# A change to a kernel

A Trainium2 kernel in raw Bass. Each change is traced through the code before it is run; then its result is given, and at the end why.

## The inputs

From the reference program:

~~~python
D_MODEL = 1024
BATCH = 1
SEQ = 256
DEPTH = 2
D_FF = 2816
RET_HEADS = 4
RET_QK_DIM = 128
RET_V_DIM = 128
RET_CHUNK = 128
MLA_HEADS = 8
MLA_NOPE = 64
MLA_ROPE = 32
MLA_V = 64
Q_LORA = 256
KV_LORA = 128
Q_BLOCK = 128
ROPE_THETA = 10000.0
EPS = 1e-6
RET_Q_W = RET_HEADS * RET_QK_DIM
RET_V_W = RET_HEADS * RET_V_DIM
IN_SPLITS = [RET_Q_W, RET_Q_W, RET_V_W, RET_V_W, Q_LORA, KV_LORA, MLA_ROPE]
IN_WIDTH = sum(IN_SPLITS)
IN_OFFSETS = list(np.cumsum(IN_SPLITS)[:-1])
MIX_WIDTH = RET_HEADS * RET_V_DIM + MLA_HEADS * MLA_V
DEPTH_2 = 1
GRID_W = 64
ATTN_HEADS = 8
ATTN_KV_HEADS = 2
GQA_GROUP = ATTN_HEADS // ATTN_KV_HEADS
HEAD_DIM = 64
ROPE_AXIS_DIM = HEAD_DIM // 2
HGRN_HEADS = 4
HGRN_DK = 128
HGRN_DV = 128
HGRN_CHUNK = 32
HGRN_SCALE = HGRN_DK ** -0.5
N_GROUPS = 4
EXPERTS_PER_GROUP = 8
N_EXPERTS = N_GROUPS * EXPERTS_PER_GROUP
TOP_K = 2
D_EXPERT = 512
ATTN_Q_W = ATTN_HEADS * HEAD_DIM
ATTN_KV_W = ATTN_KV_HEADS * HEAD_DIM
HGRN_K_W = HGRN_HEADS * HGRN_DK
def setup_inputs(seed=0):
    out = dict(first_inputs(seed))
    for name, value in second_inputs(seed + 1).items():
        if name != "x":
            out[name + "_2"] = value
    return out
def setup_inputs(seed=0):
    import zlib
    import numpy as np
    out = dict(_drawn_inputs(seed))
    spreads = {}
    factors = {'ret_head_norm': 3.318,
     'q_lat_norm': 7.483,
     'kv_lat_norm': 6.282,
     'qn_nope': 5.081,
     'qn_rope': 8.0,
     'kn_nope': 8.0,
     'kn_rope': 8.0,
     'g_mix_2': 3.902,
     'q_norm_2': 8.0,
     'k_norm_2': 8.0,
     'hgrn_norm_2': 18.97,
     'lb_fwd_2': 3.49,
     'lb_bwd_2': 3.903,
     'b_router_group_2': 30.456,
     'b_router_expert_2': 64.0,
     'g_ffn_2': 8.0,
     'w_router_group_2': 3.465,
     'w_router_expert_2': 3.402,
     'w_exp_gate_2': 3.228,
     'w_exp_up_2': 3.019,
     'w_exp_down_2': 3.013}
    for name, (base, spread) in spreads.items():
        noise = np.random.default_rng([zlib.crc32(name.encode()), seed]).standard_normal(out[name].shape)
        drawn = base * np.exp(spread * noise) if base else spread * noise
        out[name] = __import__('jax').numpy.asarray(drawn.astype(out[name].dtype))
    for name, factor in factors.items():
        out[name] = (out[name] * factor).astype(out[name].dtype)
    return out
~~~

## The kernel

This version passes the check below. Parts that the changes do not touch are left out, as marked.

~~~python
import math
from contextlib import ExitStack
import numpy as np
import concourse.bass as bass
from concourse import mybir
ACT = mybir.ActivationFunctionType
ALU = mybir.AluOpType
F32 = mybir.dt.float32
F32R = mybir.dt.float32r
I32 = mybir.dt.int32
AX = mybir.AxisListType.X
P = 128
D = 1024
S = 256
T = S // P
KC = D // P
# ... lines 17 to 32 left out
GH, GD, GC = 4, 128, 32
# ... lines 34 to 37 left out
NG, EG, NE, FE = 4, 8, 32, 512
BS = 32
Q = P // BS
MAXB = 2 * S // BS + NE
FK = FE // P
LOGITS = NG + NE
RING = 3
NORMS = ("ffn1_norm", "mix_norm", "ffn2_norm", "ffn1_norm", "mix_norm", "ffn2_norm", "g_mix_2", "g_ffn_2")
def constants():
# ... lines 47 to 62 left out
    p, k = np.arange(P)[:, None], np.arange(MAXB + 1)[None, :]
    slots = p % BS + BS * k
    ids = np.arange(NE)[None, :]
    parts = [ids - 64, BS * k, slots, BS * np.arange(1, S // BS)[None, :], ids]
    route = np.concatenate([np.broadcast_to(w, (P, w.shape[1])) for w in parts], axis=1).astype(np.float32)
    before = np.triu(np.ones((P, P)), 1)
# ... lines 69 to 74 left out
def program(nc, a, out, stages):
    with ExitStack() as ctx:
# ... lines 77 to 87 left out
        x = at("x", [P, T, D], 96)
        xn = at("xn", [P, T, D], 104)
        hboth = at("hboth", [P, KC, 2, S], 112, F32R)
        hhi, hlo = hboth[:, :, 0, :], hboth[:, :, 1, :]
        gain = at("gain", [P, D], 128)
# ... lines 93 to 185 left out
        expert_dn = [at(f"expert_dn{e}", [P, FK, D], kb + 32) for e, kb in enumerate((0, 48, 142))]
        hcol = at("hcol", [P, KC, S], 112)
        sink = at("sink", [P, D], 132)
        logits = at("logits", [P, T, LOGITS], 120)
        pick = at("pick", [P, T, 2, NE], 121)
        both = at("both", [P, T, NE], 122)
        place = at("place", [P, T, 2, NE], 122.25)
        e8 = at("e8", [P, T, NE], 122.75)
        g4 = at("g4", [P, T, 6, NG], 123)
        x8 = at("x8", [P, T, 6, EG], 123.25)
        blocks = at("blocks", [P, 3, NE], 123.75)
        fcum = at("fcum", [P, NE + 1], 125)
        cum = at("cum", [P, NE + 1], 124.25, I32)
        one = at("one", [P, T, 12], 124.5)
        diag = at("diag", [P, 8, P], 126)
        y_sb = at("y_sb", [P, D // Q], 136)
# ... lines 202 to 205 left out
        e_hidT = at("e_hidT", [P, FK, BS], 190.5)
# ... lines 207 to 211 left out
        route = at("route", [P, 2 * NE + 2 * (MAXB + 1) + S // BS - 1], 192.5)
# ... lines 213 to 216 left out
        rel = at("rel", [P, 2 * T, MAXB + 1], 202.25)
# ... lines 218 to 231 left out
        consts_loaded = sem("consts_loaded")
# ... lines 233 to 256 left out
        x_ready = sem("x_ready")
        squares_ready = sem("squares_ready")
        xn_ready = sem("xn_ready")
# ... lines 260 to 340 left out
        stored = sem("stored")
# ... lines 342 to 352 left out
        gu_landed = [sem(f"gu_landed{e}") for e in range(RING)]
        gu_rest_landed = [sem(f"gu_rest_landed{e}") for e in range(RING)]
        gu_half_done = sem("gu_half_done")
        down_landed = [sem(f"down_landed{e}") for e in range(RING)]
# ... lines 357 to 372 left out
        plan = []
        b0, m0 = 0, SLOTS - 1
        moe = stages[-1][0] == "moe"
        for st in stages[:-1] if moe else stages:
# ... lines 377 to 387 left out
        def layer(st):
            return 0 if st[0] in ("mix2", "moe") else st[1]
# ... lines 390 to 467 left out
            return (b // 2 + 1) * 16 + r * 16
        block = ctx.enter_context(nc.Block())
        @block.sync
        def _(sp):
            sp.dma_start(ident[:], a["ident"]).then_inc(x_loaded, 16)
            sp.dma_start(x[:, 0, :], a["x"][0, 0:P, :]).then_inc(x_loaded, 16)
            sp.dma_start(x[:, 1, :], a["x"][0, P:S, :]).then_inc(rest_loaded, 16)
            sp.dma_start(gcols[:], a["gcols"]).then_inc(rest_loaded, 16)
            def load_constants():
                sp.dma_start(decay[:], a["decay"]).then_inc(consts_loaded, 16)
                sp.dma_start(causal[:], a["causal"]).then_inc(consts_loaded, 16)
            def ffn_batch(i, par, cols, wait):
                _, l, n = plan[i][0]
                wg, wu, wd = (a[f"ffn{n}_w_{w}"] for w in ("gate", "up", "down"))
                for j in range(3):
                    if wait is not None:
                        sp.wait_ge(lo_ready, wait[j])
                    if j < 2:
                        src = (wg, wu)[j][l, :, bass.ds(cols * 2 * P, 2 * P)].rearrange("(k p) f -> p k f", p=P)
                        dst = raw[:, par, j, :].rearrange("p (k f) -> p k f", f=2 * P)
                    else:
                        src = wd[l, bass.ds(cols * 2 * P, 2 * P), :].rearrange("(h p) n -> p h n", p=P)
                        dst = raw[:, par, j, :].rearrange("p (h n) -> p h n", n=D)
                    sp.dma_start(dst, src).then_inc(raw_landed[par][j], 16)
            def mid_batch(i, k, wait):
                par = (plan[i][1] + k) % 2
                for j in range(3):
                    if wait is not None:
                        sp.wait_ge(lo_ready, wait[j])
                    src, n = (mid_jobs(plan[i][0][1]) if plan[i][0][0] == "mid" else mix2_jobs())[3 * k + j]
                    dst = raw[:, par, j, 0:2 * n]
                    if len(src.shape) == 3:
                        dst = dst.rearrange("p (k n) -> p k n", n=src.shape[2])
                    if len(src.shape) == 4:
                        dst = dst.rearrange("p (c k n) -> p c k n", c=src.shape[1], n=src.shape[3])
                    sp.dma_start(dst, src).then_inc(raw_landed[par][j], 16)
            for i, (st, b, m) in enumerate(plan):
                before = [None if i == 0 else last_use(i - 1, batches(i - 1) - 2 + k) for k in range(2)]
                if st[0] == "ffn":
                    for k in range(2):
                        ffn_batch(i, (b + k) % 2, k, before[k])
                        if i == k == 0:
                            load_constants()
                    ffn_batch(i, b % 2, 2, last_use(i, 0))
                    with sp.Fori(0, 4) as r:
                        for k in range(2):
                            ffn_batch(i, (b + 3 + k) % 2, r * 2 + (3 + k), [w + r * 12 for w in last_use(i, k + 1)])
                else:
                    for k in range(batches(i)):
# ... lines 517 to 523 stand in the diff
                sp.wait_ge(gu_half_done, used)
                sp.dma_start(dst[:, 0:n], src[:, 0:n]).then_inc(gu_landed[j], 16)
                sp.wait_ge(gu_done, used)
# ... lines 527 to 533 stand in the diff
                def piece(job):
                    n = 3 * ((b + job // 3) % 2) + job % 3
                    sp.wait_ge(lo_ready, mid_pos(last, job, 1) + 1)
                    t, name, o, done = (expert_gu[0], "exp_gu", n, gu_landed[0]) if n < 4 else (expert_dn[0], "exp_dn", n - 4, down_landed[0])
                    dst = t[:].rearrange("p k q n -> p (k q n)") if n < 4 else t[:].rearrange("p k n -> p (k n)")
                    c = slice(o * 2 * HALF, (o + 1) * 2 * HALF)
                    sp.dma_start(dst[:, c], a[name][0, :, c]).then_inc(
                        done if o == 0 else gu_rest_landed[0] if n == 2 else consts_loaded, 16)
                def down_part(e, j):
                    src = a["exp_dn"][e:e + 1, :, :].rearrange("e p n -> p (e n)")
                    sp.dma_start(expert_dn[j][:].rearrange("p k n -> p (k n)"), src).then_inc(down_landed[j], 16)
                def gate_up_part(e, j):
                    src = a["exp_gu"][e:e + 1, :, :].rearrange("e p n -> p (e n)")
                    dst = expert_gu[j][:].rearrange("p k q n -> p (k q n)")
                    n = KC * Q * P
                    for half, landed in enumerate((gu_landed, gu_rest_landed)):
                        c = slice(half * n, (half + 1) * n)
                        sp.dma_start(dst[:, c], src[:, c]).then_inc(landed[j], 16)
                jobs = 3 * batches(last)
                piece(jobs - 6)
                sp.wait_ge(yt_ready, 4)
                down_part(2, 2)
                for job in range(jobs - 5, jobs - 1):
                    piece(job)
                sp.wait_ge(yt_ready, 8)
                gate_up_part(2, 2)
                piece(jobs - 1)
                sp.wait_ge(x_ready, 4 * last + 4)
                gate_up_part(1, 1)
                down_part(1, 1)
                sp.wait_ge(cum_ready, 1)
                with sp.Fori(0, NE // RING - 1) as r:
                    for j in range(RING):
# ... lines 567 to 581 stand in the diff
        def _(gp):
            last_mid = None
            means = [0]
            r = small[:, 3, :]
            def rsqrt(w, y=r, c0=0):
                means[0] += 1
                gp.wait_ge(mean_ready, means[0])
                nc.gpsimd.tensor_tensor(y[:, 0:w], small[:, 1, c0:c0 + w], minus_half[:, 0:w], ALU.pow).then_inc(root_ready, 1)
            gp.dma_start(pos_i[:], a["positions"]).then_inc(tables_loaded, 16)
            gp.dma_start(freq[:], a["freq"]).then_inc(tables_loaded, 16)
            nc.gpsimd.memset(hboth[:, 0, :, :].bitcast(F32), 1.0)
            nc.gpsimd.memset(minus_half[:], -0.5).then_inc(fills_ready, 1)
            gp.wait_ge(fills_ready, 1)
            for i, (st, b, m) in enumerate(plan):
                if st[0] == "mix2":
                    gp.wait_ge(x_ready, 4 * (i - 1))
                    for dst, src in [(axial[:], a["axial"]), (lb_in[:], a["lb_cols"]), (carry[:], a["carry"]), (reach[:], a["reach"]),
                                     (g_hn[:], a["hgrn_norm_2"][0:1, :].broadcast_to([P, GD])),
                                     (g_64[:, 0, :], a["q_norm_2"][0:1, :].broadcast_to([P, AD])),
                                     (g_64[:, 1, :], a["k_norm_2"][0:1, :].broadcast_to([P, AD]))]:
                        gp.dma_start(dst, src).then_inc(m2_loaded, 16)
                    for d in range(2):
                        nc.gpsimd.memset(g_aT[d][:], 0.0).then_inc(fills_ready, 1)
                    nc.gpsimd.memset(one_col[:, 0:1], 1.0)
                    nc.gpsimd.memset(one_col[:, 1:2], math.log(0.5 * GD ** -0.5)).then_inc(fills_ready, 1)
                    gp.wait_ge(m2_loaded, 112)
                    for e in range(2):
                        weights = g_64[:, e, :].rearrange("p (o d s) -> p o d s", o=1, s=2)
                        for c, (o, k) in enumerate([(0, 0), (1, 1), (1, 0), (0, 1)]):
                            nc.gpsimd.tensor_tensor(g_tab[:, :, e, c, :], axial[:, o, :, :],
                                                    weights[:, :, :, k].broadcast_to([P, T, AD // 2]), ALU.mult).then_inc(qtab_ready, 1)
                    rsqrt(T, nr[:, 0, :])
                    rsqrt(T * GH)
                if st[0] == "ffn":
                    rsqrt(T, nr[:, 0, :])
                if st[0] == "mid":
                    if last_mid is not None:
                        gp.wait_ge(x_ready, 4 * last_mid + 4)
                    last_mid = i
                    l = st[1]
                    for dst, src in [
                        (g_ret[:], a["ret_head_norm"][l:l + 1].rearrange("a h d -> a (h d)")),
                        (g_lat[:, 0:S], a["q_lat_norm"][l:l + 1, :]), (g_lat[:, S:LAT], a["kv_lat_norm"][l:l + 1, :]),
                        (g_q[:], a["qn_rope"][l:l + 1, :]), (g_k[:], a["kn_rope"][l:l + 1, :]),
                    ]:
                        gp.dma_start(dst, src.broadcast_to([P, dst.shape[1]])).then_inc(mgain_loaded, 16)
                    for o, name in enumerate(("qn_nope", "kn_nope")):
                        gp.dma_start(gkq[0:NOPE, o:o + 1], a[name][l:l + 1, :].rearrange("o d -> d o")).then_inc(mgain_loaded, 16)
# ... lines 630 to 657 left out
            if moe:
                gp.wait_ge(msc_ready, MH * kinds("mid") + 8)
                for dst, src in [
                    (w_router[:], a["router"]),
                    (b_router[:, 0:NG], a["b_router_group_2"][0:1, :].broadcast_to([P, NG])),
                    (b_router[:, NG:], a["b_router_expert_2"][0:1, :].broadcast_to([P, NE])),
# ... lines 664 to 667 left out
                gp.dma_start(gain[:], a["g_ffn_2"][0:1, :].broadcast_to([P, D])).then_inc(tables_loaded, 16)
                rsqrt(T, nr[:, 0, :])
        @block.scalar
        def _(act):
# ... lines 672 to 684 left out
            def norm_square(i, t):
                act.wait_ge(x_ready, 4 * i + 2 * t - 2) if i else act.wait_ge(rest_loaded if t else x_loaded, 32)
# ... lines 687 to 695 left out
            def ffn(i):
# ... lines 697 to 701 left out
                def window(c, o, r, last=False):
# ... lines 703 to 711 left out
                    for j in range(2):
                        split_hi(plan[i + 1][0] if last else st, (b + k + 1) % 2, batch_value(b + k + 1, r),
# ... lines 714 to 721 left out
                for o in (20, 21):
                    window(o, o, 0, last=True)
# ... lines 724 to 853 left out
            def mixer2(i):
# ... lines 855 to 872 left out
                def factors(d):
# ... lines 874 to 879 left out
                    last = GC - 1 if d == 0 else 0
                    nc.scalar.activation(dec[:, d, :, :], g_l[d][:].rearrange("p h (n c) -> p h n c", c=GC)[:, :, :, last],
# ... lines 882 to 991 left out
                splits(46)
                turned_weights(2)
                splits(47)
                turned_weights(3)
                splits(48)
                for g in range(2):
                    high(2 + g, 2 * g, 2 * g + 2, slice(0, S), bank[2 + g])
                splits(50)
                for c in range(2):
                    for t in range(T):
                        high(4 + 2 * c + t, 4 - 4 * c, 8 - 4 * c, slice(t * P, (t + 1) * P), bank[4 + 2 * c + t])
                    splits((53, 59)[c])
            def experts(i):
                n = turned(i)
                for t in range(T):
                    act.wait_ge(x_ready, 4 * i + 2 * t - 2)
                    if t:
                        act.wait_ge(squares_ready, 2 * i + 1)
                    nc.scalar.activation(sink[:], x[:, t, :], ACT.Square, accum_out=small[:, 0, t:t + 1]).then_inc(squares_ready, 1)
                    for h in range(2 if t == 0 else 1):
                        act.wait_ge(tr_ready, n + 2 * t + h + 1)
                        nc.scalar.activation(hcol[:, 4 * h:4 * h + 4, t * P:(t + 1) * P],
                                             TR[2 * t + h][:].rearrange("p (k c) -> p k c", c=P), ACT.Copy).then_inc(hhi_ready, 1)
                act.wait_ge(logits_done, 1)
                nc.scalar.activation(logitsT[0:LOGITS, 0:P], bank[6][0:LOGITS, 0:P], ACT.Copy).then_inc(logits_copied, 1)
                act.wait_ge(root_ready, roots_by(i) + 1)
                act.wait_ge(xn_ready, T)
                for t in range(T):
                    nc.scalar.activation(xn[:, t, :], xn[:, t, :], ACT.Identity, scale=nr[:, 0, t:t + 1]).then_inc(xn_ready, 1)
                act.wait_ge(expin_ready, 1)
                nc.scalar.activation(g4[:, :, 1, :], g4[:, :, 0, :], ACT.Exp).then_inc(expout_ready, 1)
                act.wait_ge(expin_ready, 2)
                nc.scalar.activation(x8[:, :, 1, 0:1], x8[:, :, 0, 0:1], ACT.Exp).then_inc(expout_ready, 1)
                act.wait_ge(picks_ready, 2)
                for v_ in range(2):
                    for t in range(T):
                        ins = nc.scalar.activation(diag[:, 2 * (2 + v_) + t, :], ident[:], ACT.Identity, scale=one[:, t, 10 + v_:11 + v_])
                ins.then_inc(expout_ready, 1)
                for o in range(2):
                    act.wait_ge(rows_done, o + 1)
                    nc.scalar.activation(rows4[:, 2 - 2 * o:4 - 2 * o, :].rearrange("p v c -> p (v c)"), bank[7][:],
                                         ACT.Copy).then_inc(rows_ready, 1)
                act.wait_ge(cum_ready, 1)
                total = act.value_load(cum[0:1, NE:NE + 1], min_val=NE, max_val=MAXB)
                with act.Fori(0, total) as k:
                    act.wait_ge(gu_done, k + 1)
                    nc.scalar.activation(e_th[:], bank[4][:, 0:P], ACT.Tanh, scale=0.5).then_inc(eth_ready, 1)
                    act.wait_ge(ydown_done, k + 1)
                    nc.scalar.activation(y_sb[:], bank[5][:, 0:D // Q], ACT.Copy).then_inc(y_copied, 1)
# ... lines 1041 to 1046 stand in the diff
                for (s_, n0, n1) in ((sin_r, 0, RD // 2), (sin_m, RD // 2, NF)):
                    nc.scalar.activation(s_[:], ang[:, :, n0:n1], ACT.Sin).then_inc(sines_ready, 1)
                nc.scalar.preload_act_table(ACT.Tanh)
            nc.scalar.preload_act_table(ACT.Sin)
            for i, (st, b, m) in enumerate(plan):
                norm_square(i, 0)
                if i == 0:
                    norm_square(i, 1)
                norm_columns(i)
                if i == 0:
                    first_splits(0)
                    sines()
                else:
                    norm_square(i, 1)
                {"ffn": ffn, "mid": mixer, "mix2": mixer2}[st[0]](i)
            if moe:
                experts(len(plan))
        @block.vector
        def _(dve):
            steps = [0]
            roots = [0]
            def link(*ins):
                for step in ins:
                    steps[0] += 1
                    step.then_inc(dve_step, 1)
                dve.wait_ge(dve_step, steps[0])
            def split_lo(st, par, job, half, m, slot, inc=1):
                dve.wait_ge(hi_ready, m + 1)
                src = landed_view(par, st, job, half)
                nc.vector.tensor_tensor(slot_view(wlo, slot, src), src,
                                        slot_view(whi, slot, src).bitcast(F32), ALU.subtract).then_inc(lo_ready, inc)
            def first_splits(i, part):
                st, b, m = plan[i]
                for o, (job, half) in list(enumerate([(0, 0), (1, 0), (0, 1), (1, 1)]))[part]:
                    split_lo(st, b % 2, job, half, first4(m)[o], first4(m)[o], 2 if o == 1 else 1)
            def late_split(i, job):
                st, b, m = plan[i]
                split_lo(st, b % 2, job, 1, first4(m)[2 + job], first4(m)[2 + job])
            def root(means):
                means[-1].then_inc(mean_ready, 1)
                roots[0] += 1
            def rsqrt(means, w, y):
                if w <= 8:
                    root(means)
                    dve.wait_ge(root_ready, roots[0])
                    return
                link(*means)
                h, o = small[:, 1, 0:w], small[:, 4, 32:32 + w]
# ... lines 1095 to 1110 left out
            def norm_mean(i):
                dve.wait_ge(squares_ready, 2 * i + 2)
                root([mean_eps(0, T, D)])
# ... lines 1114 to 1120 left out
            def result(i, t, h):
                if i == len(plan):
                    dve.wait_ge(y_ready, ends_of(i) + 1)
                elif plan[i][0][0] == "ffn":
                    dve.wait_ge(y_ready, ends_of(i) + 2 * t + h + 1)
                elif (t, h) == (1, 0):
# ... lines 1127 to 1130 left out
            def update_row(i, scale, t):
                for h in range(2):
                    result(i, t, h)
                    by = nr[:, scale, t:t + 1] if isinstance(scale, int) else scale
                    nc.vector.scalar_tensor_tensor(x[:, t, h * 512:(h + 1) * 512], Y[2 * t + h][:], by,
                                                   x[:, t, h * 512:(h + 1) * 512],
                                                   ALU.mult, ALU.add).then_inc(x_ready, 1)
# ... lines 1138 to 1140 left out
            def ffn(i):
# ... lines 1142 to 1145 left out
                def window(c, o, last=False):
# ... lines 1147 to 1165 left out
                    for j in range(2):
                        split_lo(plan[i + 1][0] if last else st, (b + k + 1) % 2, j, o % 2,
# ... lines 1168 to 1174 left out
                for o in (20, 21):
                    window(o, o, last=True)
# ... lines 1177 to 1366 left out
            def mixer2(i):
# ... lines 1368 to 1402 left out
                def state_exponents(d):
                    last = GC - 1 if d == 0 else 0
                    dve.wait_ge(t2_ready, 3 * d + 2)
                    nc.vector.tensor_tensor(chunks(g_z[d]), column(g_l[d], last), chunks(g_z[d]), ALU.subtract).then_inc(t2_ready, 1)
# ... lines 1407 to 1424 left out
                def states(d, part):
                    dve.wait_ge(dec2_ready, d + 1)
                    dve.wait_ge(kv2_ready, 2 * d + part + 1)
                    for s_ in range(4 * part, min(4 * part + 4, NCH - 1)):
# ... lines 1429 to 1596 left out
                if not moe:
# ... lines 1598 to 1604 left out
                for t in range(T):
                    update_row(i, 0.5, t)
                    if t == 0:
                        dve.wait_ge(x_ready, 4 * i + 2)
                        nc.vector.tensor_tensor(xn[:, 0, :], x[:, 0, :], gain[:], ALU.mult).then_inc(xn_ready, 1)
            def experts(i):
                low = route[:, 0:NE]
                c = NE
                first_slot = route[:, c:c + MAXB + 1]
                c += MAXB + 1
                slot_of = route[:, c:c + MAXB + 1]
                c += MAXB + 1
                c += S // BS - 1
                ROUNDER = 1.5 * 2.0 ** 23
                iota = route[:, c:c + NE]
# ... lines 1620 to 1631 left out
                root([mean_eps(0, T, D)])
                dve.wait_ge(logits_done, 2)
                V.tensor_copy(logitsT[0:LOGITS, P:S], bank[7][0:LOGITS, 0:P]).then_inc(logits_copied, 1)
                dve.wait_ge(x_ready, 4 * i)
                V.tensor_tensor(xn[:, 1, :], x[:, 1, :], gain[:], ALU.mult).then_inc(xn_ready, 1)
# ... lines 1637 to 1642 left out
                V.memset(cum[:, 0:1].bitcast(F32), 0.0)
# ... lines 1644 to 1676 left out
                before_me = bank[5][:, 0:T * NE].rearrange("p (t n) -> p t n", t=T)
# ... lines 1678 to 1682 left out
                link(V.tensor_scalar(blocks[:, 0, :], bank[7][:, 0:NE], 1.0, (BS - 1) / 2, ALU.max, ALU.add))
                link(V.tensor_scalar(blocks[:, 1, :], blocks[:, 0, :], 1.0 / BS, ROUNDER, ALU.mult, ALU.add))
                link(V.tensor_tensor_scan(fcum[:, 1:NE + 1], blocks[:, 1, :], blocks[:, 2, :], 0.0, ALU.add, ALU.subtract))
                V.tensor_copy(cum[:, 1:NE + 1], fcum[:, 1:NE + 1]).then_inc(cum_ready, 1)
                first_block = fcum[:, 0:NE].rearrange("p (o n) -> p o n", o=1).broadcast_to([P, T, NE])
                link(V.scalar_tensor_tensor(e8[:], first_block, float(BS), bank[5][:, 0:T * NE].rearrange("p (t n) -> p t n", t=T),
                                            ALU.mult, ALU.add))
                link(V.tensor_tensor(place[:], pick[:], e8[:].rearrange("p t (o n) -> p t o n", o=1).broadcast_to([P, T, 2, NE]), ALU.mult))
                link(V.tensor_reduce(one[:, :, 2:4], place[:], AX, ALU.add))
                link(V.tensor_tensor(rel[:].rearrange("p (t e) m -> p t e m", e=2),
                                     one[:, :, 2:4].rearrange("p t (e o) -> p t e o", o=1).broadcast_to([P, T, 2, MAXB + 1]),
                                     first_slot.rearrange("p (a o m) -> p a o m", a=1, o=1).broadcast_to([P, T, 2, MAXB + 1]), ALU.subtract))
# ... lines 1695 to 1700 left out
                def slots_to_columns(value_):
                    dve.wait_ge(gathered, value_)
                    V.transpose(h_e[:].rearrange("p k s -> p (k s)"), bank[6][:, 0:D // Q]).then_inc(he_ready, 1)
# ... lines 1704 to 1709 left out
                total = dve.value_load(cum[0:1, NE:NE + 1], min_val=NE, max_val=MAXB)
# ... lines 1711 to 1725 left out
                for t in range(T):
                    dve.wait_ge(y_ready, ends_of(i) + 2 * t + 1)
                    V.tensor_copy(x[:, t, 0:512], Y[2 * t][:]).then_inc(x_ready, 1)
            def angles():
# ... lines 1730 to 1736 left out
                for part in TWO_PI:
                    link(nc.vector.scalar_tensor_tensor(ang[:], turns[:], -part, ang[:], ALU.mult, ALU.add))
# ... lines 1739 to 1762 left out
            if moe:
                experts(len(plan))
        @block.tensor
        def _(pe):
            def three(o, sh, sl, mh, ml, first, last, shared=False):
                nc.tensor.matmul(o, sh, mh, start=first, stop=False, skip_group_check=shared)
                nc.tensor.matmul(o, sh, ml, start=False, stop=False, skip_group_check=shared)
                return nc.tensor.matmul(o, sl, mh, start=False, stop=last, skip_group_check=shared)
# ... lines 1771 to 1773 left out
            def norm_columns(i):
                for g in range(2):
                    for t in range(T):
                        if i:
                            pe.wait_ge(x_ready, 4 * (i - 1) + 2 * t + g + 1)
                        elif t:
# ... lines 1780 to 1791 left out
            def ffn(i):
                st, b, m = plan[i]
                base = 22 * kind_index(i)
                def parts(slot):
# ... lines 1796 to 1798 left out
                def low_products(out_, wl, mm, used):
# ... lines 1800 to 1803 left out
                    ins.then_inc(split_used, used)
                def gate_up(o, mg, mu, sg_, su_, scale=False):
                    for e, (mm, slot) in enumerate([(mg, sg_), (mu, su_)]):
                        wh, wl = parts(slot)
# ... lines 1808 to 1814 left out
                def first_gate_up(mg, mu):
                    gate, up = ((G_[0], *parts(mg), mg, 1), (U_[0], *parts(mu), mu, 2))
# ... lines 1817 to 1823 left out
                    for out_, _, wl, mm, used in (gate, up):
                        low_products(out_, wl, mm, used)
                def down(c, o, mm, slot, first, last, used=1):
# ... lines 1827 to 1829 left out
                    for t in range(T):
                        for h in range(2):
                            ins = three(Y[2 * t + h][:], act_hi[:, o % 2, t * P:(t + 1) * P],
                                        act_lo[:, o % 2, t * P:(t + 1) * P],
                                        wh[:, h * 512:(h + 1) * 512], wl[:, h * 512:(h + 1) * 512], first, last)
                            if last:
                                ins.then_inc(y_ready, 1)
                    if not last:
                        ins.then_inc(split_used, used)
# ... lines 1839 to 1841 left out
                def chunk(c, o, first=False):
                    down(c, o, m + 3 * c, m + 3 * o, first, False)
# ... lines 1844 to 1851 left out
            def mixer(i):
                st, b, m = plan[i]
                z = kind_index(i)
                def use(ins, job, half):
                    last = (job, half) == (3 * batches(i) - 1, 1)
                    ins.then_inc(y_ready if last else split_used, 2 if (job, half) == (1, 0) else 1)
# ... lines 1858 to 1861 left out
                def linear(jobs, outs, n, part=slice(0, 4)):
                    every = [(0, 0), (1, 0), (0, 1), (1, 1)] if jobs[0] == 0 else [(j, h) for j in jobs for h in range(2)]
                    for e, (job, half) in list(enumerate(every))[part]:
# ... lines 1865 to 1914 left out
                def out_columns(job, half, sh, sl, k0, first):
                    wh, wl = split_parts(job, half, 512)
                    for kk in range(2):
                        pe.wait_ge(ymlo_ready, 4 * z + k0 + kk + 1)
                        for t in range(T):
                            c = slice(t * P, (t + 1) * P)
                            ins = three(Y[2 * t + half][:], sh[:, k0 + kk, c], sl[:, k0 + kk, c], wh[:, kk, :], wl[:, kk, :],
                                        first and kk == 0, False, True)
# ... lines 1923 to 2016 left out
                for t in range(T):
                    c = slice(t * P, (t + 1) * P)
                    for job in (16, 17):
                        for half in range(2):
# ... lines 2021 to 2029 left out
                            elif job == 17:
                                ins.then_inc(y_ready, 1)
            def mixer2(i):
                st, b, m = plan[i]
                def use(ins, job, half):
                    last = (job, half) == (3 * batches(i) - 1, 1)
                    ins.then_inc(y_ready if last else split_used, 2 if (job, half) == (1, 0) else 1)
# ... lines 2037 to 2042 left out
                def linear(jobs, outs, n, k0=0, part=slice(0, 4), shared=False, end=True):
                    every = halves_of(jobs)
                    for e, (job, half) in list(enumerate(every))[part]:
# ... lines 2046 to 2091 left out
                def chunk_products(d, part):
                    t = part if d == 0 else 1 - part
# ... lines 2094 to 2101 left out
                def across(d, part):
                    t = part if d == 0 else 1 - part
                    pe.wait_ge(dir_ready, 3 * d + 3)
                    pe.wait_ge(state_ready, 7 * d + (3, 7)[part])
                    for h in range(GH):
                        c = slice(h * GD, (h + 1) * GD)
                        for s_ in range(max(4 * part, 1), 4 * part + 4):
# ... lines 2109 to 2113 left out
                    ins.then_inc(o2_ready if d and part else inter_done, 1)
                def turn_heads():
                    pe.wait_ge(aqk_ready, 2)
                    for g, parts in enumerate((((4, 0), (0, 1)), ((1, 0), (2, 1)), ((3, 0),))):
                        for j, o in parts:
# ... lines 2119 to 2146 left out
                def gate_product(c, part):
                    linear((14 + 2 * c, 15 + 2 * c), [bank[6 + t][:] for t in range(T)], 512, part=part)
# ... lines 2149 to 2207 left out
                linear((23,), [bank[t][:] for t in range(T)], 512, k0=4, part=slice(0, 1))
                turn_weights(3)
                linear((23,), [bank[t][:] for t in range(T)], 512, k0=4, part=slice(1, 2))
# ... lines 2211 to 2221 left out
                for part in range(2):
                    pe.wait_ge(ylo_ready, 3 + part)
                    linear((24,), [bank[4 + t][:] for t in range(T)], 512, part=slice(part, part + 1))
                pe.wait_ge(mh_ready, 2)
                linear((25,), [bank[6 + t][:] for t in range(T)], 512, part=slice(0, 1))
                turn_rows(merged[0], merged_ready, 1, bank[4:6])
                linear((25,), [bank[6 + t][:] for t in range(T)], 512, part=slice(1, 2))
# ... lines 2229 to 2234 left out
                for t in range(T):
                    for c in range(2):
                        for half in range(2):
# ... lines 2238 to 2247 left out
                            elif half:
                                ins.then_inc(y_ready, 1)
            def experts(i):
                for t in range(T):
                    for h in range(2):
                        pe.wait_ge(x_ready, 4 * (i - 1) + 2 * t + h + 1)
# ... lines 2254 to 2262 left out
                        pe.wait_ge(hlo_ready, turned(i) + 1)
                    for k in range(KC):
                        ins = nc.tensor.matmul(bank[6 + t][0:LOGITS, 0:P], w_router[:, k, :], hcol[:, k, t * P:(t + 1) * P],
                                               start=k == 0, stop=k == KC - 1)
                    ins.then_inc(logits_done, 1)
                pe.wait_ge(logits_copied, 2)
                for t in range(T):
                    ins = nc.tensor.transpose(bank[4][:, t * LOGITS:(t + 1) * LOGITS], logitsT[0:LOGITS, t * P:(t + 1) * P],
                                              ident[0:LOGITS, 0:LOGITS])
                ins.then_inc(logits_done, 1)
                for t in range(T):
                    for h in range(2):
                        nc.tensor.matmul(Y[2 * t + h][:], ident[:], x[:, t, h * 512:(h + 1) * 512], start=True, stop=False,
                                         skip_group_check=True)
                def scatter(part, last):
                    for t, q_ in (((0, 0), (0, 2), (1, 1), (1, 3)), ((0, 1), (0, 3), (1, 0), (1, 2)))[part]:
                        rows_ = slice(BS * q_, BS * (q_ + 1))
                        ins = nc.tensor.matmul(Y[2 * t + q_ // 2][:, (q_ % 2) * S:(q_ % 2 + 1) * S], give[rows_, t * P:(t + 1) * P],
                                               y_sb[rows_, :], start=False, stop=last, tile_position=(BS * q_, 0),
                                               skip_group_check=True)
                        if last:
                            ins.then_inc(y_ready, 1)
                    return ins
                before, ones = square[:, 0:P], square[:, P:2 * P]
                pe.wait_ge(picks_ready, 1)
                nc.tensor.matmul(bank[5][:, 0:NE], before, both[:, 0, :], start=True, stop=True)
                nc.tensor.matmul(bank[5][:, NE:2 * NE], ones, both[:, 0, :], start=True, stop=False)
                nc.tensor.matmul(bank[5][:, NE:2 * NE], before, both[:, 1, :], start=False, stop=True).then_inc(counts_done, 1)
                nc.tensor.matmul(bank[7][:, 0:NE], ones, both[:, 0, :], start=True, stop=False)
                nc.tensor.matmul(bank[7][:, 0:NE], ones, both[:, 1, :], start=False, stop=True).then_inc(counts_done, 1)
                def rows(o):
                    nc.tensor.matmul(bank[7][:], ones, diag[:, 4 - 4 * o:8 - 4 * o, :].rearrange("p v c -> p (v c)"),
                                     start=True, stop=True).then_inc(rows_done, 1)
                def gather():
                    for t in range(T):
                        for q_ in range(Q):
                            ins = nc.tensor.matmul(bank[6][BS * q_:BS * (q_ + 1), 0:D // Q], take[:, t, :],
                                                   xn[:, t, q_ * (D // Q):(q_ + 1) * (D // Q)], start=t == 0, stop=t == 1,
                                                   tile_position=(0, BS * q_))
                    ins.then_inc(gathered, 1)
                pe.wait_ge(take_ready, 1)
                pe.wait_ge(xn_ready, 2 * T)
                gather()
                pe.wait_ge(consts_loaded, 32 + 16 * 3)
                def scatter_and_gather(k):
                    pe.wait_ge(give_ready, k + 1)
                    pe.wait_ge(y_copied, k + 1)
                    scatter(0, False).then_inc(half_given, 1)
                    pe.wait_ge(take_ready, k + 2)
# ... lines 2312 to 2318 stand in the diff
                        if c == KC // 2:
                            ins.then_inc(gu_half_done, 1)
                            if between:
                                scatter_and_gather(k)
                            if first:
                                pe.wait_ge(expout_ready, 3)
                                pe.wait_ge(cum_ready, 1)
                                rows(0)
                            pe.wait_ge(gu_rest_landed[j], landed)
                        if first and c == KC - 2:
                            pe.wait_ge(diag_ready, 1)
                            pe.wait_ge(rows_ready, 1)
                            rows(1)
                        for q_ in range(Q):
                            ins = nc.tensor.matmul(bank[4][BS * q_:BS * (q_ + 1), 0:2 * P], h_e[:, c, :], expert_gu[j][:, c, q_, :],
                                                   start=c == 0, stop=c == KC - 1, tile_position=(0, BS * q_))
                    ins.then_inc(gu_done, 1)
                    if not between:
                        scatter_and_gather(k)
                    if first:
                        pe.wait_ge(rows_ready, 2)
# ... lines 2340 to 2355 stand in the diff
                with pe.Fori(1, NE // RING) as r:
# ... lines 2357 to 2363 stand in the diff
                scatter(0, False).then_inc(half_given, 1)
                pe.wait_ge(half_given, total + 1)
                scatter(1, True)
            pe.wait_ge(fills_ready, 1)
            ones_ = hboth[:, 0, :, :].rearrange("p e c -> p (e c)").bitcast(F32)
            keep_busy(bank[1][:, 0:S], ones_[:, 0:P], ones_[:, 0:S], 4)
            pe.wait_ge(x_loaded, 32)
            nc.tensor.transpose(bank[0][:, 0:P], ident[:], ident[:]).then_inc(split_used, OPEN)
            for i, (st, b, m) in enumerate(plan):
                norm_columns(i)
                if i == 0:
                    keep_busy(bank[2][:], x[:, 0, 0:P], x[:, 0, 0:512], 3)
                {"ffn": ffn, "mid": mixer, "mix2": mixer2}[st[0]](i)
            if moe:
                experts(len(plan))
STAGES = [st for l in range(DEPTH) for st in (("ffn", l, 1), ("mid", l), ("ffn", l, 2))] + [("mix2",), ("moe",)]
def kernel(**inputs):
    import concourse.bacc as bacc
    from concourse.bass_utils import run_bass_kernel_spmd
    packed = ("w_exp_gate_2", "w_exp_up_2", "w_exp_down_2", "w_router_group_2", "w_router_expert_2")
    arrays = {k: np.ascontiguousarray(v) for k, v in inputs.items() if not k.startswith("lb_") and k not in packed}
    arrays["positions"] = np.ascontiguousarray(np.asarray(inputs["positions"])[0].reshape(T, P).T)
    bounds = np.stack([np.asarray(inputs["lb_fwd_2"]), np.asarray(inputs["lb_bwd_2"])])
    arrays["lb_cols"] = np.ascontiguousarray(bounds.reshape(2, 2, GH, GD).transpose(3, 0, 1, 2))
    gate, up, down, group, expert = (np.asarray(inputs[k])[0] for k in packed)
    gu = np.stack([w.reshape(NE, Q, KC, BS, Q, P).transpose(0, 1, 3, 2, 4, 5) for w in (gate, up)], axis=5)
    arrays["exp_gu"] = np.ascontiguousarray(gu.reshape(NE, P, 2 * KC * FE))
    arrays["exp_dn"] = np.ascontiguousarray(down.reshape(NE, Q, FK, BS, D).transpose(0, 1, 3, 2, 4).reshape(NE, P, FK * D))
    router = np.concatenate([group, expert], axis=1)
    arrays["router"] = np.ascontiguousarray(router.reshape(KC, P, LOGITS).transpose(1, 0, 2))
    norms = np.stack([np.asarray(inputs[n])[i // 3 if i < 6 else 0] for i, n in enumerate(NORMS)])
    heads = np.asarray(inputs["w_attn_branch_2"]).reshape(1, AKV, AH // AKV, AD, D)
    arrays["w_attn_branch_2"] = np.ascontiguousarray(heads.transpose(0, 2, 1, 3, 4).reshape(1, AH * AD, D))
    arrays["gcols"] = np.ascontiguousarray(norms.reshape(len(NORMS), KC, P).transpose(2, 0, 1))
    arrays.update(constants())
    nc = bacc.Bacc("TRN2", target_bir_lowering=False, num_devices=1)
    aps = {k: nc.dram_tensor(f"in_{k}", v.shape, mybir.dt.from_np(v.dtype), kind="ExternalInput").ap() for k, v in arrays.items()}
    out = nc.dram_tensor("out", (1, S, D), F32, kind="ExternalOutput").ap()
    program(nc, aps, out, STAGES)
    r = run_bass_kernel_spmd(nc, [{f"in_{k}": v for k, v in arrays.items()}], core_ids=[0])
    return r.results[0]["out"]
~~~

## The check

Each version is built for the chip and then run in the instruction-level simulator with its race detector on. The run must end, and the outputs must be finite and agree with the reference within bounds. A version can fail by a data race, a semaphore race, a deadlock, NaN or inf, wrong values, a read of memory that it has not written, or a refusal by the build. The simulator fills memory that was never written with NaN and refuses most reads of bytes that still belong to an earlier tile.

## Change 1, to the kernel above

~~~diff
--- before.py
+++ after.py
@@ -517,7 +517,7 @@
                         mid_batch(i, k, before[k] if k < 2 else last_use(i, k - 2))
                         if i == k == 0:
                             load_constants()
-            def expert(e, j, used):
+            def expert(e, j, used, parts=1):
                 src = a["exp_gu"][bass.ds(e, 1), :, :].rearrange("e p n -> p (e n)")
                 dst = expert_gu[j][:].rearrange("p k q n -> p (k q n)")
                 n = KC * Q * P
@@ -527,7 +527,10 @@
                 sp.dma_start(dst[:, n:2 * n], src[:, n:2 * n]).then_inc(gu_rest_landed[j], 16)
                 sp.wait_ge(ydown_done, used)
                 src = a["exp_dn"][bass.ds(e, 1), :, :].rearrange("e p n -> p (e n)")
-                sp.dma_start(expert_dn[j][:].rearrange("p k n -> p (k n)"), src).then_inc(down_landed[j], 16)
+                n = FK // parts * D
+                for part in range(parts):
+                    c = slice(part * n, (part + 1) * n)
+                    sp.dma_start(expert_dn[j][:].rearrange("p k n -> p (k n)")[:, c], src[:, c]).then_inc(consts_loaded if part else down_landed[j], 16)
             if moe:
                 last = len(plan) - 1
                 st, b, m = plan[last]
@@ -567,15 +570,13 @@
                         expert(r * RING + (RING + j), j, sp.value_load(cum[0:1, bass.ds(r * RING + (j + 1), 1)],
                                                                        min_val=1, max_val=MAXB))
                 for e in range(NE // RING * RING, NE):
-                    expert(e, e % RING, sp.value_load(cum[0:1, e - RING + 1:e - RING + 2], min_val=1, max_val=MAXB))
+                    expert(e, e % RING, sp.value_load(cum[0:1, e - RING + 1:e - RING + 2], min_val=1, max_val=MAXB),
+                           2 if e == NE - 1 else 1)
             for t in range(T):
                 for h in range(2):
-                    if not moe:
-                        sp.wait_ge(x_ready, 4 * len(stages) - 2 * (T - 1 - t))
-                    elif h == 0:
-                        sp.wait_ge(x_ready, 4 * len(plan) + t + 1)
-                    else:
-                        sp.wait_ge(xn_ready, 2 * T + t + 1)
+                    if moe and h:
+                        continue
+                    sp.wait_ge(x_ready, 4 * len(plan) + t + 1 if moe else 4 * len(stages) - 2 * (T - 1 - t))
                     sp.dma_start(out[0, t * P:(t + 1) * P, h * 512:(h + 1) * 512], x[:, t, h * 512:(h + 1) * 512]).then_inc(stored, 16)
             sp.wait_ge(stored, 32 * T)
         @block.gpsimd
@@ -1041,6 +1042,9 @@
                 for t in range(T):
                     act.wait_ge(y_ready, ends_of(i) + 2 * t + 2)
                     nc.scalar.activation(x[:, t, 512:1024], Y[2 * t + 1][:], ACT.Copy).then_inc(xn_ready, 1)
+                for t in range(T):
+                    act.wait_ge(xn_ready, 2 * T + t + 1)
+                    act.dma_start(out[0, t * P:(t + 1) * P, 512:1024], x[:, t, 512:1024]).then_inc(stored, 16)
             def sines():
                 act.wait_ge(angles_ready, 1)
                 nc.scalar.activation(turns[:], ang[:], ACT.Sin, scale=0.5).then_inc(sines_ready, 1)
@@ -2312,7 +2316,7 @@
                     gather()
                     pe.wait_ge(half_given, k + 1)
                     scatter(1, False).then_inc(given, 1)
-                def block_of(k, j, landed, between, first=False):
+                def block_of(k, j, landed, between, first=False, last=False):
                     pe.wait_ge(gu_landed[j], landed)
                     pe.wait_ge(he_ready, k + 1)
                     for c in range(KC):
@@ -2340,16 +2344,18 @@
                     pe.wait_ge(down_landed[j], landed)
                     pe.wait_ge(ehid_ready, k + 1)
                     for c in range(FK):
+                        if last and c == FK // 2:
+                            pe.wait_ge(consts_loaded, 32 + 16 * 4)
                         for q_ in range(Q):
                             ins = nc.tensor.matmul(bank[5][BS * q_:BS * (q_ + 1), 0:D // Q], e_hidT[:, c, :],
                                                    expert_dn[j][:, c, q_ * (D // Q):(q_ + 1) * (D // Q)],
                                                    start=c == 0, stop=c == FK - 1, tile_position=(0, BS * q_))
                     ins.then_inc(ydown_done, 1)
-                def expert(e, j, round_, between=False, first=False):
+                def expert(e, j, round_, between=False, first=False, last=False):
                     lo = pe.value_load(cum[0:1, bass.ds(e, 1)], min_val=0, max_val=MAXB)
                     hi = pe.value_load(cum[0:1, bass.ds(e + 1, 1)], min_val=1, max_val=MAXB)
                     with pe.Fori(lo, hi) as k:
-                        block_of(k, j, (round_ + 1) * 16, between, first)
+                        block_of(k, j, (round_ + 1) * 16, between, first, last)
                 pe.wait_ge(cum_ready, 1)
                 for j in range(RING):
                     expert(j, j, 0, first=j == 0)
@@ -2357,7 +2363,7 @@
                     for j in range(RING):
                         expert(r * RING + j, j, r)
                 for e in range(NE // RING * RING, NE):
-                    expert(e, e % RING, e // RING, between=True)
+                    expert(e, e % RING, e // RING, between=True, last=e == NE - 1)
                 total = pe.value_load(cum[0:1, NE:NE + 1], min_val=NE, max_val=MAXB)
                 pe.wait_ge(give_ready, total + 1)
                 pe.wait_ge(y_copied, total + 1)
~~~

### Trace

1. The diff, hunk by hunk.
 - SP `expert` gains `parts=1`.
 - The down load goes into `expert_dn[j]` in `parts` column slices. The first counts on `down_landed[j]`, later ones on `consts_loaded`.
 - The call for e == NE - 1 passes 2.
 - SP's output loop skips h == 1 when `moe` and keeps its `x_ready` wait.
 - ACT gains two waits on `xn_ready` and two DMAs from `x[:, t, 512:1024]` to `out`, counted on `stored`.
 - PE `block_of` and `expert` gain `last`. When it is set, a wait on `consts_loaded` for `32 + 16 * 4` stands before c == FK // 2. The tail call sets it for e == 31.

2. Slices of the down load. FK = 4 and D = 1024, so a row is 4096 floats. With `parts=1`, `n = FK // parts * D` = 4096 and slice 0:4096 is the former transfer. With 2, n = 2048, giving 0:2048 and 2048:4096. `src` views DRAM as (e n) with e = 1, width 4096, so both sides agree. `n` is reassigned only after the gate/up transfers have used KC*Q*P, so those are untouched. `c` is local to `expert`.

3. Which chunks does PE read before the new wait? `expert_dn[j][:, c, ...]` for c = 0, 1 lies in columns 0:2048, covered by `down_landed[j]`. For c = 2, 3 it lies in 2048:4096, the second DMA. The wait stands at c == 2, before the first such matmul, and boundary and slice agree exactly.

4. Counts on `down_landed[1]`. NE // RING * RING = 30, so the tail is e = 30 (j 0) and e = 31 (j 1). Expert 31 waits for (31 // 3 + 1) * 16 = 176. The increments come from `down_part(1, 1)` and from e = 4, 7, ..., 31: eleven loads, 176. The last contributes once, from part 0. Neither short nor early.

5. Counts on `consts_loaded`. `load_constants` gives 32. `piece` runs for jobs-6 through jobs-1, six consecutive jobs, so n takes each of 0..5 once. n = 0 counts on `gu_landed[0]`, n = 2 on `gu_rest_landed[0]`, n = 4 (o = 0) on `down_landed[0]`. n = 1, 3 and 5 go to `consts_loaded`: 48, total 80, which matches the existing `32 + 16 * 3`. The new part brings it to 96 = `32 + 16 * 4`, once only, since just e = 31 passes 2.

6. Can the shared semaphore confuse a wait? The DMA completion semaphore climbs in pieces, and the Trainium skill's DMA page warns that transfers in flight together on one semaphore can fill each other's count. If the new part could be in flight while PE waits for 80, that wait would be unsafe. Before the part is issued, SP runs `sp.wait_ge(gu_half_done, used)` with used = cum[29]. Every expert has at least one block (`ALU.max` with 1.0), so used is at least 29. PE increments `gu_half_done` only inside blocks, and `pe.wait_ge(consts_loaded, 32 + 16 * 3)` comes before any block. The earlier 80 has therefore fully arrived before the sixth transfer starts, and 96 can be reached only by that transfer's full 16. No other wait on `consts_loaded` is in the printed lines. The mixers' earlier-stage work precedes the expert blocks through the data passed between stages.

7. Overwriting slot 1. Expert 28 was its former reader. SP waits `ydown_done` for cum[29], the number of blocks of experts 0..28. `ydown_done` is attached to the last matmul of each block, so both slices are written after expert 28's last read. Part 1 needs no wait of its own because it follows the same SP wait. Experts 29 and 30 use slots 2 and 0.

8. Progress at expert 31. First block: PE waits at c = 2 for a DMA that depends only on cum[29] blocks, finished earlier. SP issues part 1 straight after part 0, with nothing between. If expert 31 has several blocks, later waits for 96 already hold. No cycle. The wait falls inside the bank[5] accumulation, between c = 1 and c = 2; a gap between matmuls does not change the written bits, and no other PE instruction is put into the group. `start=c == 0` and `stop=c == FK - 1` are unchanged. Argument order `(k, j, landed, between, first, last)` matches the definition.

9. Removed SP waits. The former h == 1 branch waited for `xn_ready` 2T+t+1 before storing the right half. That transfer has left SP, and the wait went with it to ACT. SP now stores h == 0 after `x_ready` 4*len(plan)+t+1, incremented by the DVE copy of `x[:, t, 0:512]`: the same value as before. For non-moe the expression gives the former 4*len(stages) - 2*(T-1-t).

10. ACT stores. `xn_ready` goes to 2 by DVE's two multiplications and to 4 by ACT's two Identity scalings, which wait for T. The two right-half copies then make it 5 and 6. The new waits are 5 for t = 0 and 6 for t = 1. Does program order alone have to cover copy-to-DMA? It does not: the wait is on increments attached to the copies themselves. Could 5 be met by copy 1 instead of copy 0? The ScalarE queue is strict FIFO by the PSUM page, and copy 0 is issued first, so 5 is its increment. Both copies are issued before the first wait, so ACT does not block itself.

11. Legality and bytes. A plain fp32 copy SBUF to DRAM from ACT is an HWDGE transfer, with no cast or accumulation. Columns 512:1024 of `out` do not overlap SP's 0:512. Nobody writes `x` afterwards in the printed code: DVE's tail copy touches 0:512 only.

12. The end. `sp.wait_ge(stored, 32 * T)` asks for 64. SP gives 2 * 16 and ACT 2 * 16, exactly 64. All four are needed to meet the only wait on `stored`, so mixing two issuers does not make an intermediate threshold ambiguous.

13. Weighing. No count is off and no operand is illegal. The riskiest new access is PE's read of `expert_dn[1][:, 2:4]` for expert 31, closed by `pe.wait_ge(consts_loaded, 32 + 16 * 4)`; its reused semaphore is made safe by SP's `gu_half_done` wait. The remaining doubt is an unseen use of `consts_loaded` in omitted lines. The forecast is that the version passes.

Verdict before the run: it passes the check (chance of passing: 93 in 100).

### Result

The version passed the check. It also gave the right result on a Trainium2 chip.

## Why change 1 passed

A near version failed with a semaphore race:

~~~text
SemaphoreRace: PE (I-9730) waits for semaphore $239 down_landed1 >= 176, which can be met by SP (I-841) (incremented it to 176) and also by SP (I-842) (incremented it to 192): on hardware the wait may pass after either.
~~~

From that version to this one:

~~~diff
--- before.py
+++ after.py
@@ -531,5 +531,5 @@
                 for part in range(parts):
                     c = slice(part * n, (part + 1) * n)
-                    sp.dma_start(expert_dn[j][:].rearrange("p k n -> p (k n)")[:, c], src[:, c]).then_inc(down_landed[j], 16)
+                    sp.dma_start(expert_dn[j][:].rearrange("p k n -> p (k n)")[:, c], src[:, c]).then_inc(consts_loaded if part else down_landed[j], 16)
             if moe:
                 last = len(plan) - 1
@@ -2346,5 +2346,5 @@
                     for c in range(FK):
                         if last and c == FK // 2:
-                            pe.wait_ge(down_landed[j], landed + 16)
+                            pe.wait_ge(consts_loaded, 32 + 16 * 4)
                         for q_ in range(Q):
                             ins = nc.tensor.matmul(bank[5][BS * q_:BS * (q_ + 1), 0:D // Q], e_hidT[:, c, :],
~~~

The easiest place to break is the split load of `expert_dn[1]` for expert 31. Its halves are issued back to back with no wait between them, so the wait for the first half alone needs a count that the second cannot fill. `then_inc(consts_loaded if part else down_landed[j], 16)` provides that.

Expert 31 waits for (31 // 3 + 1) * 16 = 176 on `down_landed[1]`, which its eleven loads 1, 4, ..., 31 reach exactly with part 0. Part 1 takes `consts_loaded` from 80 to 96, where PE waits before `c == FK // 2`.

The reuse is safe because PE passes `pe.wait_ge(consts_loaded, 32 + 16 * 3)` before any block, and SP's `sp.wait_ge(gu_half_done, used)` needs blocks to have run before it issues the load.

In the near version both halves counted on `down_landed[j]`. Its message names PE waiting for 176, which SP I-841 (to 176) or I-842 (to 192) could meet; by the count above these are the eleventh and twelfth transfers on the semaphore, parts 0 and 1 of expert 31. The DMA page gives the rule: increments arrive separately from up to 16 engines, so two transfers in flight on one semaphore can fill each other's count. PE could then read columns 0:2048 before they landed. The later wait for 192 does not protect that first read.

The trace in hindsight. Step 6 decided it: it asked whether the sixth `consts_loaded` increment could be in flight during the wait for 80, and closed that with the `gu_half_done` wait. Step 4 recounts to 11 * 16 = 176, step 5 to 32 + 48 = 80 and then 96, and step 12 to 4 * 16 = 64. Step 6 limited itself to printed waits on `consts_loaded`, and step 11 limited itself to printed writers of `x`; the simulator pass shows no race reported there, and the chip run gave the right result. Step 4 said part 0 contributes once, but did not name the danger of both parts sharing `down_landed[1]`, which the near version shows.

To carry over. When one DMA is split into parts that are consumed separately, check that no part in flight can fill another part's wait. If a part borrows an older semaphore, find what orders the part's increment after each earlier wait on it, or after the increments that the wait counted.
